# A change to a kernel

A Trainium2 kernel in raw Bass. Each change is traced through the code before it is run; then its result is given, and at the end why.

## The inputs

From the reference program:

~~~python
D_MODEL = 1024
BATCH = 1
SEQ = 128
DEPTH = 1
DEC_BATCH = 1
DEC_SEQ = 1024
PAST_LEN = 128
GRID_W = 64
D_MIX = D_MODEL
D_POOL = D_MIX // 2
POOL_WINDOWS = (2, 4, 8, 16)
POOL_GROUP = D_POOL // len(POOL_WINDOWS)
D_SSM = D_MIX - D_POOL
SSM_P = 16
SSM_G = D_SSM // SSM_P
SSM_N = 64
D_FF = 4 * D_MODEL
EPS = 1e-6
kernel_name = "hybrid_pool_s5_dit_prefix_step"
F32 = jnp.float32
_drawn_inputs = setup_inputs
def setup_inputs(seed: int = 0) -> dict:
    key = jax.random.key(seed)
    ks = iter(jax.random.split(key, 40))
    def nrm(shape, scale):
        return jax.random.normal(next(ks), shape, F32) * scale
    n_idx = jnp.arange(SSM_N, dtype=F32)
    return {
        "x_prompt": nrm((BATCH, SEQ, D_MODEL), 1.0),
        "x_sample": nrm((DEC_BATCH, DEC_SEQ, D_MODEL), 1.0),
        "state_ssm": nrm((DEC_BATCH, DEPTH, 2, SSM_G, SSM_N, 2), 0.3),
        "c": nrm((DEC_BATCH, D_MODEL), 1.0),
        "c_ctx": nrm((D_MODEL,), 1.0),
        "norm_mix": 1.0 + nrm((DEPTH, D_MODEL), 0.02),
        "norm_mlp": 1.0 + nrm((DEPTH, D_MODEL), 0.02),
        "w_ada": nrm((DEPTH, D_MODEL, 6 * D_MODEL), 0.5 * D_MODEL ** -0.5),
        "b_ada": nrm((DEPTH, 6 * D_MODEL), 0.02),
        "w_in": nrm((DEPTH, D_MODEL, D_MIX), D_MODEL ** -0.5),
        "w_out": nrm((DEPTH, D_MIX, D_MODEL), D_MIX ** -0.5),
        "pool_w": nrm((DEPTH, len(POOL_WINDOWS), POOL_GROUP, POOL_GROUP), POOL_GROUP ** -0.5),
        "pool_scale": 1.0 + nrm((DEPTH, D_POOL), 0.1),
        "ssm_a_re": -0.5 + nrm((DEPTH, 2, SSM_G, SSM_N), 0.01),
        "ssm_a_im": math.pi * n_idx + nrm((DEPTH, 2, SSM_G, SSM_N), 0.01),
        "ssm_log_dt": jax.random.uniform(next(ks), (DEPTH, 2, SSM_G), F32,
                                         math.log(1e-3), math.log(1e-1)),
        "ssm_b_re": nrm((DEPTH, 2, SSM_G, SSM_N, SSM_P), (0.5 / SSM_P) ** 0.5),
        "ssm_b_im": nrm((DEPTH, 2, SSM_G, SSM_N, SSM_P), (0.5 / SSM_P) ** 0.5),
        "ssm_c_re": nrm((DEPTH, 2, SSM_G, SSM_P, SSM_N), (0.5 / SSM_N) ** 0.5),
        "ssm_c_im": nrm((DEPTH, 2, SSM_G, SSM_P, SSM_N), (0.5 / SSM_N) ** 0.5),
        "ssm_d": nrm((DEPTH, SSM_G, SSM_P), 1.0),
        "ssm_w_glu": nrm((DEPTH, D_SSM, D_SSM), D_SSM ** -0.5),
        "w_mlp1": nrm((DEPTH, D_MODEL, D_FF), D_MODEL ** -0.5),
        "w_mlp2": nrm((DEPTH, D_FF, D_MODEL), D_FF ** -0.5),
        "norm_out": 1.0 + nrm((D_MODEL,), 0.02),
    }
def setup_inputs(seed=0):
    import zlib
    import numpy as np
    out = dict(_drawn_inputs(seed))
    spreads = {}
    factors = {'state_ssm': 4.738,
     'norm_mix': 3.119,
     'norm_mlp': 6.582,
     'pool_scale': 2.874,
     'ssm_a_re': 4.353,
     'ssm_c_re': 5.579,
     'ssm_c_im': 5.411,
     'norm_out': 2.856}
    for name, (base, spread) in spreads.items():
        noise = np.random.default_rng([zlib.crc32(name.encode()), seed]).standard_normal(out[name].shape)
        drawn = base * np.exp(spread * noise) if base else spread * noise
        out[name] = __import__('jax').numpy.asarray(drawn.astype(out[name].dtype))
    for name, factor in factors.items():
        out[name] = (out[name] * factor).astype(out[name].dtype)
    return out
~~~

## The kernel

This version passes the check below. Parts that the changes do not touch are left out, as marked.

~~~python
import concourse.bass as bass
from concourse import mybir
F32 = mybir.dt.float32
F32R = mybir.dt.float32r
ALU = mybir.AluOpType
ACT = mybir.ActivationFunctionType
P = 128
D = 1024
KB = D // P
LAT, CTX = 1024, 128
T = LAT + CTX
TT = T // P
TG = 384
NG = T // TG
# ... lines 15 to 20 stand in the diff
FC = 256
NFC = DFF // FC
ROWS, GW = 16, 64
EPS = 1e-6
MAGIC = 1.5 * 2.0 ** 23
TWO_PI = (6.28125, 1.93500518798828125e-3, 3.0199159819e-7)
PITCH = GW + 8
PADDED = 31 * PITCH + 8
FLAT_CTX = ROWS * PITCH + 8
# ... lines 30 to 35 stand in the diff
RESERVED = 16 * KBYTE + 128
def build(nc, x_prompt, x_sample, state_ssm, c, c_ctx, norm_mix, norm_mlp, w_ada, b_ada, w_in, w_out, pool_w,
          pool_scale, ssm_a_re, ssm_a_im, ssm_log_dt, ssm_b_re, ssm_b_im, ssm_c_re, ssm_c_im, ssm_d,
          ssm_w_glu, w_mlp1, w_mlp2, norm_out, inv_count, y_prompt, y_sample, new_state):
    V, S, PE, GP = nc.vector, nc.scalar, nc.tensor, nc.gpsimd
    def at(name, shape, offset, dt=F32):
        return nc.alloc_sbuf_tensor_at(name, list(shape), dt, offset=offset)
    R_X, R_W, R_RAW, R_A, R_U, R_P, R_S, R_C = (RESERVED + k * 512 for k in (0, 144, 208, 240, 304, 340, 376, 395))
# ... lines 44 to 47 left out
    RAW = [at(f"raw{i}", [P, 1024], R_RAW + i * 4 * KBYTE) for i in range(4)]
# ... lines 49 to 56 left out
    def tiny(name, shape):
        n = 4
        for x in shape[1:]:
            n *= x
        small[0] += (n + 31) // 32 * 32
        return at(name, shape, small[0] - (n + 31) // 32 * 32)
    VEC = tiny("vector_rows", [36, P])
# ... lines 64 to 70 stand in the diff
    ZI = tiny("z_im", [P, Q])
    SGN = tiny("sign", [P, 1])
    TB = tiny("b_tmp", [P, Q, SP])
    PT = [tiny(f"pow_tmp{i}", [P, 4, Q]) for i in range(2)]
    ST = tiny("state_rows", [Q, N, 2])
    STR = tiny("state_rows_split", [Q, 2, N])
    assert small[0] <= R_P
    B1 = at("b_bar", [P, Q, SP], R_C)
    PR = at("pow_re", [P, L + 1, Q], R_C + 4096)
# ... lines 80 to 86 stand in the diff
    CSG = at("c_sign", [P, 1], R_C + 10176)
    ONE = at("ones", [1, 2], R_C + 10208)
    STAT = [at(f"stat{i}", [P, TT], R_C + 10240 + 64 * i) for i in range(3)]
    H0S = at("first_states", [P, Q], R_C + 10336)
# ... lines 91 to 97 stand in the diff
    Y = [at(f"y_chunks{i}", [P, GB, CH], R_U + i * 9216) for i in range(2)]
    C1 = at("c_signed", [P, Q, SP], R_X + 54 * KBYTE)
    C2 = at("c_turned", [P, Q, SP], R_X + 58 * KBYTE)
    CS = at("c_rows", [P, 8, 3, N], R_X + 62 * KBYTE)
    TPQ = at("fold_pq", [P, 1152], R_S)
    TP, TQ = at("fold_p", [P, 576], R_S), at("fold_q", [P, 576], R_S + 2304)
# ... lines 104 to 110 stand in the diff
    CTXB = at("ctx_sums", [P, CTX], R_W + 13 * KBYTE + 512)
    RZ = at("column_sums", [P, PADDED], R_X + 44 * KBYTE)
# ... lines 113 to 119 stand in the diff
    YH = at("y_hi", [P, 4, TG], o3, F32R)
    YL = at("y_lo", [P, 4, TG], o3 + 6 * KBYTE, F32R)
    STO = at("state_out", [Q, N, 2], R_S + 9216)
    SZ = [at(f"sigmoid{i}", [P, TG], R_S + 1536 * i) for i in range(2)]
    SO = at("ssm_out", [P, TG], R_S + 3072)
# ... lines 125 to 137 left out
    BANK = [nc.alloc_psum_tensor(f"bank{i}", [P, 512], F32) for i in range(8)]
    def scratch(name, shape):
        return nc.dram_tensor(name, shape, F32, kind="Internal").ap()
    UD, YD = scratch("u_rows", (512, T)), scratch("ssm_rows", (512, T))
    GD = scratch("gates", (2, 2, D))
# ... lines 143 to 160 left out
    N_ADA0, N_IN, N_ADA2, N_HALF, N_GLU = 16, 8, 2 * (KB + 1), 4, 2
# ... lines 162 to 170 left out
    PARTS = [1, 0, 2, 3, 4, 5]
# ... lines 172 to 182 left out
    xs_v = x_sample[0].rearrange("(c j) d -> c j d", j=L)
    xp_v = x_prompt[0].rearrange("(c j) d -> j c d", j=L)
# ... lines 185 to 196 left out
    def rows(buf, r0, r1, shift=0):
# ... lines 198 to 208 left out
    def _(sp):
        def free(n):
# ... lines 211 to 221 left out
            elif m < FIRST_GLU:
                sp.wait_ge(s.ada_used, N_ADA0 + N_ADA2 + m - FIRST_ADA4 + 1)
            else:
                sp.wait_ge(s.w_split, W_GLU + m - FIRST_GLU + 1)
        def load(n, dst, src):
            free(n)
            sp.dma_start(dst, src).then_inc(raw_in[n % 4], 16)
        def load_ada(n, part, k):
            load(n, RAW[n % 4][:], ada_v[:, k, part * D:(part + 1) * D])
        def load_ada_unit(u):
            n = FIRST_ADA2 + u if u < N_ADA2 else FIRST_ADA4 + u - N_ADA2
            part, k = 2 + u // (KB + 1), u % (KB + 1)
            if k < KB:
                load_ada(n, part, k)
            else:
                load(n, RAW[n % 4][0:1, :], b_ada[:, part * D:(part + 1) * D])
# ... lines 238 to 240 left out
        def load_u(b):
# ... lines 242 to 244 left out
            for j in range(L):
                sp.dma_start(U[b][j * SP:(j + 1) * SP, :, :], ud[:, :, j * CH:(j + 1) * CH]).then_inc(u_in[b], 16)
# ... lines 247 to 249 left out
        for i in range(N_ADA0):
            load_ada(i, PARTS[i // KB], i % KB)
        for i in range(N_IN - 1):
            load_in(i)
# ... lines 254 to 261 stand in the diff
        for k, src in enumerate((ssm_c_re, ssm_c_im, ssm_c_re)):
            sp.dma_start(CS[:, :, k, :], src[0].rearrange("d (b g) p n -> (g p) (d b) n", g=8)).then_inc(s.cs_in, 16)
        for u in range(4, N_ADA2):
            load_ada_unit(u)
# ... lines 266 to 269 left out
        def store_y(b, h):
            sp.wait_ge(s.y_ev, 8 * b + 4 * (h + 1))
            g0 = b * GB + 8 * h
            for j in range(L):
                sp.dma_start(yd[:, g0:g0 + 8, j * CH:(j + 1) * CH], Y[b][j * SP:(j + 1) * SP, 8 * h:8 * h + 8, :])\
                  .then_inc(yd_w[b], 16)
        for h in range(2):
            store_y(0, h)
        sp.wait_ge(s.pooled, 4)
# ... lines 279 to 292 stand in the diff
            load(n, RAW[n % 4][:].rearrange("p (k f) -> p k f", k=2), glu_v[:, 2 * i:2 * i + 2, :])
        for i in range(2):
            n = FIRST_OUT2 + i
# ... lines 296 to 303 left out
        for g, q in enumerate((s.yr0, s.yr1, s.yr2)):
            for k in range(4):
                dst = YR[:, k, :]
                if g < 2:
                    sp.dma_start(lat_j3(dst[:, g * TG:(g + 1) * TG]), yds[:, k, 3 * g:3 * g + 3, 0:CL]).then_inc(q, 16)
                else:
                    sp.dma_start(lat_j3(dst[:, 2 * TG:LAT]), yds[:, k, 6:8, 0:CL]).then_inc(q, 16)
                    sp.dma_start(dst[:, LAT:T].rearrange("p (j c) -> p j c", c=CC), yds[:, k, :, CL:CH]).then_inc(q, 16)
# ... lines 312 to 316 left out
        with sp.Fori(0, NFC) as ch:
            for i in range(4):
                n = FIRST_MLP + i
                sp.wait_ge(s.w_split, ch * 4 + (W1 + i - 4 + 1))
                if i < 2:
                    dst, src = RAW[n % 4][:].rearrange("p (k f) -> p k f", k=4), w1_v[:, 4 * i:4 * i + 4, bass.ds(ch * FC, FC)]
                else:
                    dst, src = RAW[n % 4][:], w_mlp2[0, bass.ds(ch * FC + (i - 2) * P, P), :]
                sp.dma_start(dst, src).then_inc(raw_in[n % 4], 16)
        for t in range(TT):
            sp.wait_ge(s.y_final, t + 1)
            if t < L:
                sp.dma_start(ys_v[:, t, :], ACC[:, t, :]).then_inc(s.out_w, 16)
            else:
                for j in range(L):
                    sp.dma_start(yp_v[j], ACC[j * CC:(j + 1) * CC, t, :]).then_inc(s.out_w, 16)
# ... lines 333 to 335 left out
    def _(gp):
        GP.memset(ID[:], 0.0).then_inc(s.id_zero, 1)
        gp.wait_ge(s.id_zero, 1)
        GP.affine_select(out=ID[:], in_=ID[:], compare_op=ALU.not_equal, fill=1.0, base=0, pattern=[[-1, P]],
                         channel_multiplier=1).then_inc(s.id_ready, 1)
        gp.wait_ge(s.id_ready, 1)
        GP.memset(SGN[0:N, :], -1.0).then_inc(s.sgn_ready, 1)
        gp.wait_ge(s.sgn_ready, 1)
        GP.memset(SGN[N:P, :], 1.0).then_inc(s.sgn_ready, 1)
        gp.wait_ge(s.sgn_ready, 2)
        GP.memset(ONE[:], 1.0).then_inc(s.sgn_ready, 1)
        for t in range(TT):
            if t:
                gp.wait_ge(s.ada_used, t)
            if t < L:
                gp.dma_start(XS[t][:], xs_v[:, t, :]).then_inc(x_in[t], 16)
# ... lines 352 to 359 stand in the diff
        gp.wait_ge(s.inv_in, 16)
        gp.dma_start(INV[1][:], inv_count[1].partition_broadcast(P)).then_inc(s.inv_in, 16)
# ... lines 362 to 367 stand in the diff
            for j in range(L):
                gp.dma_start(LOC[b][j * SP:(j + 1) * SP, :, :], kv[:, :, (L - 1 - j) * SP:(L - 1 - j) * SP + P]).then_inc(loc_in[b], 16)
        def load_counts(gi):
            gp.wait_ge(s.inv_read, gi - 1)
            gp.wait_ge(s.inv_in, 16 * gi)
            gp.dma_start(INV[gi % 2][:], inv_count[gi].partition_broadcast(P)).then_inc(s.inv_in, 16)
# ... lines 374 to 376 left out
        gp.wait_ge(s.gates_w, 16 * 2)
        gp.wait_ge(s.pooled, 4)
        gp.dma_start(GB1[:].rearrange("p a d -> p (a d)"), GD[0].rearrange("a d -> (a d)").partition_broadcast(P)).then_inc(s.gb1_in, 16)
        def add_gated(i, buf):
            o_ = i % 18
            gp.wait_ge(s.ev_dve, i + 1)
            a = ACC[:, o_ // 2, (o_ % 2) * 512:(o_ % 2) * 512 + 512]
            if i:
                gp.wait_ge(s.acc, i)
            GP.tensor_tensor(a, a, buf[:], ALU.add).then_inc(s.acc, 1)
        for i in range(18):
            if i in (0, 6, 10):
                gp.wait_ge((s.acc_in0, s.acc_in1, s.acc_in2)[(0, 6, 10).index(i)], 16)
            if i == 16:
                gp.wait_ge(s.acc_ctx_in, 16 * L)
# ... lines 392 to 397 stand in the diff
        for i in range(18, B_STRAIGHT):
            add_gated(i, BT4[i % 3])
        gp.wait_ge(s.ev_dve, B_STRAIGHT)
        gp.wait_ge(s.gates_w, 16 * 4)
        gp.dma_start(GBT[:].rearrange("p a d -> p (a d)"), GD[1].rearrange("a d -> (a d)").partition_broadcast(P)).then_inc(s.gb_in, 16)
        gp.wait_ge(s.tr, 2 * TT)
        gp.dma_start(NO[:], norm_out.partition_broadcast(P)).then_inc(s.no_in, 16)
        with gp.Fori(0, NFC) as ch:
            for i in range(18):
                gp.wait_ge(s.ev_dve, ch * 18 + (B_STRAIGHT + i + 1))
                gp.wait_ge(s.acc, ch * 18 + (B_STRAIGHT + i))
                a = ACC[:, i // 2, (i % 2) * 512:(i % 2) * 512 + 512]
                GP.tensor_tensor(a, a, BT[i % 4][:], ALU.add).then_inc(s.acc, 1)
    @block.scalar
    def _(act):
        act.dma_start(LDT[:], ssm_log_dt[0].rearrange("d g -> (d g)").unsqueeze(1)).then_inc(s.dtab_in, 16)
        act.dma_start(AR[:], ssm_a_re[0].rearrange("d g n -> (d g) n")).then_inc(s.dtab_in, 16)
        act.dma_start(AI[:], ssm_a_im[0].rearrange("d g n -> (d g) n")).then_inc(s.dtab_in, 16)
        for k in range(2):
            part = PARTS[k]
            act.dma_start(BIAS0[:, k * D:(k + 1) * D], b_ada[:, part * D:(part + 1) * D]).then_inc(s.bias0_in, 16)
        for dst, top, bot in ((BX, ssm_b_re, ssm_b_im), (BY, ssm_b_im, ssm_b_re)):
            act.dma_start(dst[0:N], top[0].rearrange("d g n p -> n (d g) p")).then_inc(s.b_in, 16)
            act.dma_start(dst[N:P], bot[0].rearrange("d g n p -> n (d g) p")).then_inc(s.b_in, 16)
        act.wait_ge(s.col_ready, 1)
        S.activation(COL[:, 0:16], COL[:, 0:16], ACT.Silu).then_inc(s.silu_done, 1)
        act.wait_ge(s.dtab_in, 48)
        S.activation(DT[:], LDT[:], ACT.Exp).then_inc(s.tab_dt, 1)
        act.wait_ge(s.tab_th, 1)
        S.activation(EX[:], M1[:], ACT.Exp).then_inc(s.tab_e, 1)
        act.wait_ge(s.tab_th, 2)
        S.activation(SR[:], RT[:], ACT.Sin).then_inc(s.tab_sin, 1)
        S.activation(SH[:], RT[:], ACT.Sin, scale=0.5).then_inc(s.tab_sin, 1)
        def stats(t, src, dump, base):
            S.activation(dump, src, ACT.Square, accum_out=STAT[0][:, t:t + 1]).then_inc(s.sq, 1)
            act.wait_ge(s.sq, base + t + 1)
            S.activation(STAT[1][:, t:t + 1], STAT[0][:, t:t + 1], ACT.Sqrt, bias=EPSB[:], scale=1.0 / D).then_inc(s.root, 1)
# ... lines 435 to 471 left out
        for part in range(2):
# ... lines 473 to 491 left out
        def project(a):
# ... lines 493 to 498 left out
            if i < 4:
                if i >= 2:
                    act.wait_ge(uds[i - 2], 16)
                dst = PROJ[i % 2]
                if g < 2:
                    S.activation(dst[:, 3 * g:3 * g + 3, 0:CL], lat_j3(src), ACT.Copy).then_inc(s.in_ev, 1)
                else:
                    S.activation(dst[:, 6:8, 0:CL], lat_j3(src[:, 0:256]), ACT.Copy).then_inc(s.in_part, 1)
                    S.activation(dst[:, :, CL:CH], src[:, 256:384].rearrange("p (j c) -> p j c", c=CC), ACT.Copy).then_inc(s.in_ev, 1)
                    act.wait_ge(s.in_ev, a + 1)
                    act.wait_ge(s.in_part, i + 1)
                    act.dma_start(UD[i * P:(i + 1) * P, :].rearrange("p (j c) -> p j c", c=CH), dst[:]).then_inc(uds[i], 16)
            else:
                dst = POOL[:, i - 4, :]
                dl = dst[:, 0:LAT].rearrange("p (c j) -> p j c", j=L)
                if g < 2:
                    S.activation(dl[:, 3 * g:3 * g + 3, :], lat_j3(src), ACT.Copy).then_inc(s.in_ev, 1)
                else:
                    S.activation(dl[:, 6:8, :], lat_j3(src[:, 0:256]), ACT.Copy).then_inc(s.in_part, 1)
                    S.activation(dst[:, LAT:T].rearrange("p (c j) -> p j c", j=L),
                                 src[:, 256:384].rearrange("p (j c) -> p j c", c=CC), ACT.Copy).then_inc(s.in_ev, 1)
# ... lines 520 to 536 stand in the diff
                for k in WB_AT.get((i, g), ()):
                    turned_wb(k)
            if i + 2 < N_IN:
# ... lines 540 to 544 left out
        for p_ in range(16, 32):
# ... lines 546 to 553 left out
        def pad(gi):
            if gi == 0:
                act.wait_ge(s.pad_zero, 1)
                act.wait_ge(s.in_part, 8)
                act.wait_ge(s.in_ev, 24)
            else:
                act.wait_ge(s.pad_read, gi)
            S.activation(pad_rows, POOL[:, gi, 0:LAT].rearrange("p (r c) -> p r c", c=GW), ACT.Copy).then_inc(s.pad_act, 1)
            S.activation(pad_ctx, POOL[:, gi, LAT:T], ACT.Copy).then_inc(s.pad_act, 1)
        n_half = [0]
        def ada_row(part, hf):
            n = n_half[0]
            n_half[0] += 1
            row = ROW2[0 if part < 4 else 1]
            act.wait_ge(s.ada_used, N_ADA0 + (KB + 1) * (part - 1))
            if n:
                act.wait_ge(s.gates_w if n in (1, 2, 7) else s.cols2, {1: 16, 2: 32, 7: 48}.get(n, n - 2))
            for i in range(2):
                S.activation(row[:, 256 * i:256 * i + 256], BANK[4 + part % 2][64 * hf + 32 * i:64 * hf + 32 * i + 2, 0:256], ACT.Copy)\
# ... lines 573 to 579 stand in the diff
            S.activation(ADA[3 if part == 3 else 2][:, :, 4 * hf:4 * hf + 4], cols, ACT.Copy).then_inc(s.acts, 1)
        def kernels_out(b):
            for i in range(8):
                act.wait_ge(s.kk_mm, 8 * b + i + 1)
                S.activation(KK[b][:, 2 * i:2 * i + 2].rearrange("p g e c -> p (g e c)"), BANK[6 + i % 2][0:SP, 0:480], ACT.Copy)\
                 .then_inc(s.kk_ready, 1)
        def y_out(b, i):
            act.wait_ge(s.y_mm, 8 * b + i + 1)
            S.activation(Y[b][:, 2 * i:2 * i + 2, :].rearrange("p g c -> p (g c)"), BANK[i % 4][:, 0:2 * CH], ACT.Gelu_apprx_tanh)\
             .then_inc(s.y_ev, 1)
        pad(0)
        for hf in range(2):
# ... lines 592 to 604 stand in the diff
            act.wait_ge(s.map_mm, NG * (i // NG + 1))
            S.activation(POOL[:, i // NG, i % NG * TG:(i % NG + 1) * TG], BANK[i % 4][:, 0:TG], ACT.Copy,
                         scale=COL[:, 32 + i // NG:33 + i // NG]).then_inc(s.map_ev, 1)
# ... lines 608 to 610 left out
        for g in range(NG):
            S.activation(XH[:, 0:4, g * TG:(g + 1) * TG], POOL[:, :, g * TG:(g + 1) * TG], ACT.Copy).then_inc(s.mix_hi, 1)
# ... lines 613 to 616 left out
        act.wait_ge(s.yd_w0, 16 * 2 * L)
        kernels_out(1)
        for hf in range(2):
            ada_row(4, hf)
            ada_col(4, hf)
        for hf in range(2):
# ... lines 623 to 627 left out
        act.wait_ge(s.cx_h, 2)
        for g, q in enumerate((s.yr0, s.yr1, s.yr2)):
            act.wait_ge(q, 16 * (8 if g == 2 else 4))
            S.activation(y_split(g)[0], YR[:, :, g * TG:(g + 1) * TG], ACT.Copy).then_inc(s.y_split_hi, 1)
# ... lines 632 to 634 left out
        for g in range(NG):
            for m in range(4):
# ... lines 637 to 639 left out
                S.activation(SZ[a % 2][:], BANK[a % 4][:, 0:TG], ACT.Sigmoid).then_inc(s.ev_act, 1)
# ... lines 641 to 663 left out
        def act_chunk(ch, last=False):
            for i in range(6):
# ... lines 666 to 670 left out
                S.activation(RL[i % 2][:], BANK[i % 4][:, 0:TG], ACT.Relu).then_inc(s.ev_act, 1)
# ... lines 672 to 683 left out
    def _(dve):
        count = [0]
        def then(ins):
            count[0] += 1
            ins.then_inc(s.dve, 1)
            dve.wait_ge(s.dve, count[0])
        tt, ts, stt = V.tensor_tensor, V.tensor_scalar, V.scalar_tensor_tensor
        then(V.memset(PR[:, 0, :], 1.0))
        V.memset(PI[:, 0, :], 0.0).then_inc(s.tabs, 1)
        V.memset(EPSB[:], EPS).then_inc(s.tabs, 1)
# ... lines 694 to 696 left out
        V.tensor_copy(COL[:], BANK[7][:, 0:36]).then_inc(s.col_ready, 1)
# ... lines 698 to 701 left out
        V.tensor_scalar(KT[:], KT[:], MAGIC, None, ALU.subtract).then_inc(s.tab_th, 1)
# ... lines 703 to 705 left out
        then(stt(RT[:], KT[:], -TWO_PI[2], RT[:], ALU.mult, ALU.add))
        ts(RT[:], RT[:], 3.1415925, -3.1415925, ALU.min, ALU.max).then_inc(s.tab_th, 1)
        dve.wait_ge(s.tab_sin, 2)
        then(tt(C0[:], SH[:], SH[:], ALU.mult))
        then(ts(C0[:], C0[:], -2.0, 1.0, ALU.mult, ALU.add))
# ... lines 711 to 725 stand in the diff
        then(tt(TAB[:, 3, 0:N], M3[:], RD[:], ALU.mult))
        V.tensor_copy(TAB[:, :, N:P], TAB[:, :, 0:N]).then_inc(s.tabs, 1)
        def to_state(b, d, h):
            gs = slice(b * GB + 8 * h, b * GB + 8 * h + 8)
            q0 = d * G + gs.start
            out = WB[b][:, d, 8 * h:8 * h + 8, :].rearrange("n g (j p) -> n g j p", p=SP)
            powers = [t_[:, L - 1::-1, q0:q0 + 8] if d == 0 else t_[:, 0:L, q0:q0 + 8] for t_ in (PR, PI)]
# ... lines 733 to 739 left out
            tt(out, out, tmp, ALU.add).then_inc(s.wbt, 1)
            dve.wait_ge(s.wbt, 4 * b + 2 * d + h + 1)
        def from_state(b, d, h):
            q0 = d * G + b * GB + 8 * h
            out = CA[b][:, d, 8 * h:8 * h + 8, :].rearrange("n g (j p) -> n g j p", p=SP)
            powers = [t_[:, 1:L + 1, q0:q0 + 8] if d == 0 else t_[:, L:0:-1, q0:q0 + 8] for t_ in (PR, PI)]
# ... lines 746 to 752 left out
            tt(out, out, tmp, ALU.add).then_inc(s.ca_ready, 1)
            dve.wait_ge(s.ca_ready, 4 * b + 2 * d + h + 1)
        def normed(t, src, dst, base):
            dve.wait_ge(s.root, base + t + 1)
            then(V.reciprocal(STAT[2][:, t:t + 1], STAT[1][:, t:t + 1]))
            ts(dst, src, STAT[2][:, t:t + 1], None, ALU.mult).then_inc(s.xn, 1)
        def affine(t, ht, ada, base):
            cond = 0 if t < L else 1
            dve.wait_ge(s.tr, base + t + 1)
            if base + t >= 2:
                dve.wait_ge(s.h_lo, base + t - 1)
# ... lines 764 to 806 left out
        tt(BY[:], BY[:], TB[:], ALU.add).then_inc(s.tabs, 1)
# ... lines 808 to 811 left out
        for k in range(4):
# ... lines 813 to 815 left out
            else:
                V.tensor_copy(ADA[1][:, :, 4 * (k - 2):4 * (k - 2) + 4], cols).then_inc(s.ada0, 1)
# ... lines 818 to 822 left out
            round_lo(t, HT0, 0)
            if t < 2:
                split_lo(t, FIRST_IN + t)
# ... lines 826 to 903 stand in the diff
            if gi == 0:
                dve.wait_ge(s.rz_zero, 1)
            src = PAD0
            for st in range(gi + 1):
                back, ahead = halves(st)
                ext = w // 2 - (1 << st)
                if st < gi:
                    lo, hi = 8 - ext, FLAT_CTX + CTX + ext
                    ins = tt(PB[st % 2][:, lo:hi], src[:, lo - back:hi - back], src[:, lo + ahead:hi + ahead], ALU.add)
                else:
# ... lines 914 to 917 left out
                    ins = tt(CTXB[:], src[:, lo - back:hi - back], src[:, lo + ahead:hi + ahead], ALU.add)
                if st == 0:
                    ins.then_inc(s.pad_read, 1)
# ... lines 921 to 925 left out
            for st in range(gi + 1):
                back, ahead = halves(st)
                ext = w // 2 - (1 << st)
                dst = PB[st % 2]
# ... lines 930 to 938 left out
            tt(lat_in, rows(src, 0, ROWS), lat_in, ALU.subtract).then_inc(s.pooled, 1)
            dve.wait_ge(s.pooled, gi + 1)
        def gate_out(i):
            o_ = i % 18
            cond = 0 if o_ // 2 < L else 1
            dve.wait_ge(s.mm_dve, i + 1)
            if i >= 3:
                dve.wait_ge(s.acc, i - 2)
            gate, buf = (GB1, BT3) if i < 18 else (GBT, BT4)
            tt(buf[i % 3][:], BANK[i % 4][:], gate[:, cond, (o_ % 2) * 512:(o_ % 2) * 512 + 512], ALU.mult).then_inc(s.ev_dve, 1)
        dve.wait_ge(s.pe_small, 3)
        V.tensor_copy(H0S[:], BANK[6][:, 4 * Q:5 * Q]).then_inc(s.h0_ready, 1)
        dve.wait_ge(s.h_lo, TT)
# ... lines 952 to 960 left out
                to_state(1, d, h)
        split_lo(4, FIRST_IN + 4)
        for p_ in range(1, 16, 2):
# ... lines 964 to 971 stand in the diff
        for d in range(2):
            for h in range(2):
                from_state(0, d, h)
# ... lines 975 to 981 left out
        for g in range(NG):
            cols = slice(g * TG, (g + 1) * TG)
            dve.wait_ge(s.mix_hi, g + 1)
            tt(XL[:, 0:4, cols], POOL[:, :, cols], XH[:, 0:4, cols].bitcast(F32), ALU.subtract).then_inc(s.mix_pool, 1)
# ... lines 986 to 988 left out
        for h in range(2):
            from_state(1, 1, h)
        dve.wait_ge(s.st_act, 24)
# ... lines 992 to 1004 stand in the diff
            split_lo(W_GLU + w, FIRST_GLU + w)
        for g in range(NG):
            dve.wait_ge(s.y_split_hi, g + 1)
            tt(y_split(g)[1], YR[:, :, g * TG:(g + 1) * TG], y_split(g)[0].bitcast(F32), ALU.subtract).then_inc(s.y_split, 1)
# ... lines 1009 to 1011 left out
        for g in range(NG):
            cols = slice(g * TG, (g + 1) * TG)
            for m in range(4):
# ... lines 1015 to 1020 left out
                tt(XL[:, 4 + m, cols], SO[:], XH[:, 4 + m, cols].bitcast(F32), ALU.subtract).then_inc(s.mix_ready, 1)
# ... lines 1022 to 1041 left out
        dve.wait_ge(s.h_lo, 2 * TT)
# ... lines 1043 to 1065 left out
        def chunk(ch, last=False):
# ... lines 1067 to 1087 left out
    def _(pe):
        mm = PE.matmul
# ... lines 1090 to 1106 left out
        for part in range(2):
# ... lines 1108 to 1163 left out
        def states(i):
            b, d, g0 = i // 16, i % 2, 2 * (i % 16 // 2)
# ... lines 1166 to 1186 left out
        for p_ in range(16, 32):
            states(p_)
        for b in range(8):
# ... lines 1190 to 1194 left out
            PE.transpose(BANK[6 + b % 2][:, P:2 * P], CS[:, b, 1:3, :].rearrange("p k n -> p (k n)"), ID[:]).then_inc(s.c_mm, 1)
        def ada_unit2(u):
            part, k = 2 + u // (KB + 1), u % (KB + 1)
            n = FIRST_ADA2 + u if u < N_ADA2 else FIRST_ADA4 + u - N_ADA2
            raw_landed(pe, n)
            if k == 0 and part == 4:
                pe.wait_ge(s.gates_w, 16 * 2)
            if k == 0 and part == 5:
                pe.wait_ge(s.acts, 2)
            cv = COL[:, 0:16].rearrange("p (a k) -> p a k", a=2)[:, :, k % KB]
            for j in range(4):
                o = BANK[4 + part % 2][32 * j:32 * j + 2, 0:256]
                if k < KB:
                    last = mm(o, cv, RAW[n % 4][:, 256 * j:256 * j + 256], start=(k == 0), stop=False, skip_group_check=True)
                else:
                    last = mm(o, ONE[:], RAW[n % 4][0:1, 256 * j:256 * j + 256], start=False, stop=True, skip_group_check=True)
            last.then_inc(s.ada_used, 1)
        def ada_turn(part):
            for hf in range(2):
# ... lines 1214 to 1220 stand in the diff
                pe.wait_ge(s.ca_ready, 4 * (b + 1))
                if b == 0:
                    pe.wait_ge(s.dd_ready, 1)
# ... lines 1224 to 1226 left out
            for n in range(2):
# ... lines 1228 to 1231 left out
                mm(o[:, 112:128], B1[:, G + g, :], C1[:, G + g, :], start=False, stop=False, skip_group_check=True)
                mm(o[:, 112:128], B1[:, g, :], C1[:, g, :], start=False, stop=False, skip_group_check=True)
                mm(o[:, 112:128], ID[0:SP, 0:SP], DD[:, g, :], start=False, stop=True, skip_group_check=True)
                last = mm(o[:, 128:240], B1[:, g, :], CA[b][:, 0, gl, 0:112], start=False, stop=True, skip_group_check=True)
            last.then_inc(s.kk_mm, 1)
# ... lines 1237 to 1243 stand in the diff
                pe.wait_ge(s.st_act, 24)
            else:
                pe.wait_ge(s.ev_dve, (17, 18, 15, 16)[i])
            for n in range(2):
# ... lines 1248 to 1256 stand in the diff
            gi, g = i // NG, i % NG
            if i >= 4:
                pe.wait_ge(s.map_ev, i - 3)
# ... lines 1260 to 1266 left out
            else:
                mm(lat_j3(out[:, 0:256]), PWS[:, gi, :], lat[:, 6:8, :], start=True, stop=True)
                last = mm(out[:, 256:384].rearrange("p (j c) -> p j c", c=CC), PWS[:, gi, :],
                          src[:, LAT:T].rearrange("p (c j) -> p j c", j=L), start=True, stop=True)
            last.then_inc(s.map_mm, 1)
        for u in range(KB + 1):
# ... lines 1273 to 1280 stand in the diff
        pe.wait_ge(s.pw_in, 16)
        for i in range(12):
            channel_map(i)
# ... lines 1284 to 1308 left out
        pe.wait_ge(s.cx_h, 2)
        pe.wait_ge(s.kk_ready, 16)
        PE.transpose(BANK[6][0:Q, 0:P], FIN[:], ID[:]).then_inc(s.fin_mm, 1)
# ... lines 1312 to 1404 left out
~~~

## The check

Each version is built for the chip and then run in the instruction-level simulator with its race detector on. The run must end, and the outputs must be finite and agree with the reference within bounds. A version can fail by a data race, a semaphore race, a deadlock, NaN or inf, wrong values, a read of memory that it has not written, or a refusal by the build. The simulator fills memory that was never written with NaN and refuses most reads of bytes that still belong to an earlier tile.

## Change 1, to the kernel above

~~~diff
--- before.py
+++ after.py
@@ -15,6 +15,8 @@
 L = 8
 CL, CC = LAT // L, CTX // L
 CH = CL + CC
+NR, NK = 16, CH // 16
+KL = CL // 16
 G, N, SP = 32, 64, 16
 Q = 2 * G
 DFF = 4 * D
@@ -30,6 +32,8 @@
 FLAT = FLAT_CTX + CTX + 8
 GB = G // 2
 KK_AT = 5
+SPLIT_AT = (3, 11, 18)
+GATE_AT = (0, 1, 2, 3, 5, 6, 7, 8, 9, 10, 11, 13, 15, 17, 18, 19, 20, 21)
 WB_AT = {(1, 0): (0, 1), (1, 1): (2, 3), (1, 2): (4, 5), (2, 0): (6, 7),
          (3, 0): (8, 9), (3, 1): (10, 11), (3, 2): (12, 13), (4, 0): (14, 15)}
 KBYTE = 1024
@@ -64,7 +68,7 @@
     LDT = tiny("log_dt", [Q, 1])
     DT = tiny("dt", [Q, 1])
     AR, AI, EX, TH, KT, RT = (tiny(n, [Q, N]) for n in ("a_re", "a_im", "growth", "angle", "turns", "rest"))
-    SR, SH, C0, NR, DEN, RD = (tiny(n, [Q, N]) for n in ("sine", "half_sine", "cosine", "nom", "den", "rden"))
+    SR, SH, C0, NUM, DEN, RD = (tiny(n, [Q, N]) for n in ("sine", "half_sine", "cosine", "nom", "den", "rden"))
     M1, M2, M3, M4 = (tiny(f"m{i}", [Q, N]) for i in range(4))
     TAB = tiny("tables", [Q, 4, P])
     ZR, ZS, ZT, ZU = (tiny(n, [P, Q]) for n in ("z_re", "z_im_signed", "z_re_signed", "z_im_neg"))
@@ -80,7 +84,6 @@
     PI = at("pow_im", [P, L + 1, Q], R_C + 6400)
     ID = at("identity", [P, P], R_C + 8704)
     AQ = at("a8_im_signed", [P, Q], R_C + 9216)
-    FIN = at("ctx_final", [P, Q], R_C + 9472)
     ADA = [at(f"ada_cols{i}", [P, 2, KB], R_C + 9728 + 64 * i) for i in range(4)]
     COL = at("vector_cols", [P, 36], R_C + 9984)
     EPSB = at("eps", [P, 1], R_C + 10144)
@@ -91,7 +94,9 @@
     PROJ = [at(f"proj{i}", [P, L, CH], R_U + 9216 + i * 4608) for i in range(2)]
     WB = [at("to_state_a", [P, 2, GB, P], R_A), at("to_state_b", [P, 2, GB, P], R_W + 16 * KBYTE)]
     U = [at(f"u_chunks{i}", [P, GB, CH], R_U + i * 9216) for i in range(2)]
-    H = [at("states_a", [P, 2, GB, CH], R_P), at("states_b", [P, 2, GB, CH], R_X + 18 * KBYTE)]
+    H = [at("states_a", [P, G, NR, NK], R_P), at("states_b", [P, G, NR, NK], R_X + 18 * KBYTE)]
+    E = [at("block_sums_a", [P, G, NK], R_S + 7680), at("block_sums_b", [P, G, NK], R_X + 72448)]
+    FIN = at("ctx_final", [P, Q], R_C + 9472)
     CA = [at("from_state_a", [P, 2, GB, P], R_X), at("from_state_b", [P, 2, GB, P], R_P)]
     LOC = [at("local_a", [P, GB, P], R_X + 36 * KBYTE), at("local_b", [P, GB, P], R_X + 54 * KBYTE)]
     KK = [at("kernels_a", [SP, GB, 15, SP], R_W + 16 * KBYTE), at("kernels_b", [SP, GB, 15, SP], R_A + 20 * KBYTE)]
@@ -104,7 +109,7 @@
     AR_, AI_ = ([at(f"a{8 << i}_{n}", [P, Q], R_S + 4608 + 512 * (i - 1) + 256 * k) for i in range(1, 7)]
                 for k, n in enumerate(("re", "im_signed")))
     DD = at("d_diag", [SP, G, SP], R_S + 7680)
-    ROW2 = [at("ada_row2_0", [2, 512], R_X + 16 * KBYTE), at("ada_row2_1", [2, 512], R_X + 70 * KBYTE)]
+    ROW2 = [at("ada_row2_0", [2, 512], R_X + 16 * KBYTE)[0:2, :], at("ada_row2_1", [34, 512], R_S + 7680)[32:34, :]]
     POOL = at("pool_in", [P, 4, T], R_A + 14336)
     PWS = at("pool_w_sb", [P, 4, P], R_W + 13 * KBYTE + 1024)
     PAD0 = at("padded", [P, FLAT], R_W + 8 * KBYTE)
@@ -113,7 +118,6 @@
     PB = [at("sums0", [P, PADDED], R_A), at("sums1", [P, PADDED], R_X + 62 * KBYTE)]
     INV = [at("inv_count_b0", [P, T], R_A + 8960), at("inv_count_b1", [P, T], R_W)]
     GB1 = at("gate_b_first", [P, 2, D], R_X + 62 * KBYTE)
-    PS_, QS_ = (at(f"last_{n}", [P, 2, GB], R_S + 512 * k) for k, n in enumerate("pq"))
     ACC = at("acc", [P, TT, D], R_A)
     o3 = R_A + 36 * KBYTE
     YR = at("y_rows", [P, 4, T], R_P)
@@ -254,8 +258,6 @@
         load_u(0)
         load_in(N_IN - 1)
         load_u(1)
-        sp.wait_ge(s.h_lo, TT)
-        sp.dma_start(DD[:].rearrange("p g c -> p (g c)"), ssm_d[0].rearrange("g p -> (g p)").partition_broadcast(SP)).then_inc(s.dd_in, 16)
         for u in range(4):
             load_ada_unit(u)
         sp.wait_ge(s.in_mm, 24)
@@ -279,14 +281,7 @@
         sp.dma_start(ACC[:, 0:3, :], xs_v[:, 0:3, :]).then_inc(s.acc_in0, 16)
         sp.wait_ge(s.mix_pool, NG)
         sp.dma_start(ACC[:, 3:5, :], xs_v[:, 3:5, :]).then_inc(s.acc_in1, 16)
-        for u in range(N_ADA2, N_ADA2 + 10):
-            load_ada_unit(u)
-        sp.wait_ge(s.loc_in1, 16 * L)
-        sp.dma_start(ACC[:, 5:L, :], xs_v[:, 5:L, :]).then_inc(s.acc_in2, 16)
-        sp.wait_ge(s.yd_w0, 16 * 2 * L)
-        for j in range(L):
-            sp.dma_start(ACC[j * CC:(j + 1) * CC, L, :], xp_v[j]).then_inc(s.acc_ctx_in, 16)
-        for u in range(N_ADA2 + 10, 2 * N_ADA2):
+        for u in range(N_ADA2, 2 * N_ADA2):
             load_ada_unit(u)
         for i in range(N_GLU):
             n = FIRST_GLU + i
@@ -352,8 +347,11 @@
             else:
                 for j in range(L):
                     gp.dma_start(XS[t][j * CC:(j + 1) * CC, :], xp_v[j]).then_inc(x_in[t], 16)
-        gp.wait_ge(s.dd_in, 16)
-        GP.tensor_tensor(DD[:], DD[:], ID[0:SP, 0:SP].unsqueeze(1).to_broadcast([SP, G, SP]), ALU.mult).then_inc(s.dd_ready, 1)
+        def skip_weights():
+            gp.wait_ge(s.cx_h, 1)
+            gp.dma_start(DD[:].rearrange("p g c -> p (g c)"), ssm_d[0].rearrange("g p -> (g p)").partition_broadcast(SP)).then_inc(s.dd_in, 16)
+            gp.wait_ge(s.dd_in, 16)
+            GP.tensor_tensor(DD[:], DD[:], ID[0:SP, 0:SP].unsqueeze(1).to_broadcast([SP, G, SP]), ALU.mult).then_inc(s.dd_ready, 1)
         gp.wait_ge(s.st_mm, 16)
         gp.dma_start(INV[0][:], inv_count[0].partition_broadcast(P)).then_inc(s.inv_in, 16)
         gp.wait_ge(s.in_mm, 24)
@@ -362,6 +360,7 @@
         GP.memset(PAD0[:], 0.0).then_inc(s.pad_zero, 1)
         GP.memset(RZ[:], 0.0).then_inc(s.rz_zero, 1)
         gp.dma_start(PWS[:], pool_w[0].rearrange("i c d -> c i d")).then_inc(s.pw_in, 16)
+        skip_weights()
         def turn_local(b):
             gp.wait_ge(s.kk_ready, 8 * (b + 1))
             kv = KK[b][:].rearrange("p g e c -> p g (e c)")
@@ -392,6 +391,12 @@
             add_gated(i, BT3[i % 3])
             if i == KK_AT:
                 turn_local(1)
+            if i == KK_AT + 2:
+                gp.wait_ge(s.loc_in1, 16 * L)
+                gp.dma_start(ACC[:, 5:L, :], xs_v[:, 5:L, :]).then_inc(s.acc_in2, 16)
+                gp.wait_ge(s.yd_w0, 16 * 2 * L)
+                for j in range(L):
+                    gp.dma_start(ACC[j * CC:(j + 1) * CC, L, :], xp_v[j]).then_inc(s.acc_ctx_in, 16)
         gp.wait_ge(s.cx_h, 2)
         gp.wait_ge(s.y_mm, 16)
         gp.dma_start(GBT[:].rearrange("p a d -> p (a d)"), GD[0].rearrange("a d -> (a d)").partition_broadcast(P)).then_inc(s.gb_in, 16)
@@ -520,17 +525,11 @@
         def states_out(i):
             b, d, g0 = i // 16, i % 2, 2 * (i % 16 // 2)
             act.wait_ge(s.st_mm, i + 1)
-            src = BANK[4 + i % 4 if b == 0 else i % 4][:, 0:2 * CH].rearrange("p (g c) -> p g c", g=2)
-            hs = H[b][:, d, g0:g0 + 2, :]
-            o = d * G + b * GB + g0
-            if d == 0:
-                S.activation(hs[:, :, 1:CL], src[:, :, 0:CL - 1], ACT.Copy).then_inc(s.st_part, 1)
-                S.activation(hs[:, :, CL + 1:CH], src[:, :, CL:CH - 1], ACT.Copy).then_inc(s.st_part, 1)
-                S.activation(FIN[:, o:o + 2].unsqueeze(2), src[:, :, CH - 1:CH], ACT.Copy).then_inc(s.st_act, 1)
-            else:
-                S.activation(hs[:, :, CL - 1:0:-1], src[:, :, 1:CL], ACT.Copy).then_inc(s.st_part, 1)
-                S.activation(hs[:, :, CH - 1:CL:-1], src[:, :, CL + 1:CH], ACT.Copy).then_inc(s.st_part, 1)
-                S.activation(FIN[:, o:o + 2].unsqueeze(2), src[:, :, CL:CL + 1], ACT.Copy).then_inc(s.st_act, 1)
+            src = BANK[4 + i % 4 if b == 0 else i % 4][:, 0:2 * CH].rearrange("p (g k r) -> p g r k", g=2, r=NR)
+            q = d * GB + g0
+            body, edge = (src[:, :, 0:NR - 1, :], src[:, :, NR - 1, :]) if d == 0 else (src[:, :, NR - 1:0:-1, :], src[:, :, 0, :])
+            S.activation(H[b][:, q:q + 2, 1:NR, :], body, ACT.Copy).then_inc(s.st_part, 1)
+            S.activation(E[b][:, q:q + 2, :], edge, ACT.Copy).then_inc(s.st_act, 1)
         for i in range(N_IN):
             for g in range(NG):
                 project(NG * i + g)
@@ -573,7 +572,7 @@
                  .then_inc(s.row2, 1)
             if part in (2, 5):
                 act.wait_ge(s.row2, 2 * (n + 1))
-                act.dma_start(GD[0 if part == 2 else 1, :, hf * 512:hf * 512 + 512], row[:]).then_inc(s.gates_w, 16)
+                act.dma_start(GD[0 if part == 2 else 1, :, hf * 512:hf * 512 + 512], row).then_inc(s.gates_w, 16)
         def ada_col(part, hf):
             act.wait_ge(s.cols2, 2 * (part - 3) + hf + 1)
             cols = BANK[4 + part % 2][:, 256 + 8 * hf:264 + 8 * hf].rearrange("p (k a) -> p a k", a=2)
@@ -592,13 +591,13 @@
             ada_row(2, hf)
         pad(1)
         kernels_out(0)
+        pad(2)
         for hf in range(2):
             ada_row(3, hf)
             ada_col(3, hf)
-        pad(2)
+        pad(3)
         for i in range(8):
             y_out(0, i)
-        pad(3)
         for w in range(2):
             split_hi(W_OUT1 + w, FIRST_OUT1 + w)
         for i in range(12):
@@ -711,15 +710,15 @@
         dve.wait_ge(s.tab_e, 1)
         then(tt(TAB[:, 0, 0:N], EX[:], C0[:], ALU.mult))
         then(tt(TAB[:, 1, 0:N], EX[:], SR[:], ALU.mult))
-        then(ts(NR[:], TAB[:, 0, 0:N], 1.0, None, ALU.subtract))
+        then(ts(NUM[:], TAB[:, 0, 0:N], 1.0, None, ALU.subtract))
         then(tt(M1[:], AR[:], AR[:], ALU.mult))
         then(tt(M2[:], AI[:], AI[:], ALU.mult))
         then(tt(DEN[:], M1[:], M2[:], ALU.add))
         then(V.reciprocal(RD[:], DEN[:]))
-        then(tt(M1[:], NR[:], AR[:], ALU.mult))
+        then(tt(M1[:], NUM[:], AR[:], ALU.mult))
         then(tt(M2[:], TAB[:, 1, 0:N], AI[:], ALU.mult))
         then(tt(M3[:], TAB[:, 1, 0:N], AR[:], ALU.mult))
-        then(tt(M4[:], NR[:], AI[:], ALU.mult))
+        then(tt(M4[:], NUM[:], AI[:], ALU.mult))
         then(tt(M1[:], M1[:], M2[:], ALU.add))
         then(tt(M3[:], M3[:], M4[:], ALU.subtract))
         then(tt(TAB[:, 2, 0:N], M1[:], RD[:], ALU.mult))
@@ -826,78 +825,98 @@
         def states_out(i):
             b, d, g0 = i // 16, i % 2, 2 * (i % 16 // 2)
             dve.wait_ge(s.st_mm, i + 1)
-            src = BANK[4 + i % 4][:, 0:2 * CH].rearrange("p (g c) -> p g c", g=2)
-            hs = H[b][:, d, g0:g0 + 2, :]
-            o = d * G + b * GB + g0
-            then(V.tensor_copy(hs[:, :, CL - 1:0:-1], src[:, :, 1:CL]))
-            then(V.tensor_copy(hs[:, :, CH - 1:CL:-1], src[:, :, CL + 1:CH]))
-            V.tensor_copy(FIN[:, o:o + 2].unsqueeze(2), src[:, :, CL:CL + 1]).then_inc(s.st_dve, 1)
+            src = BANK[4 + i % 4][:, 0:2 * CH].rearrange("p (g k r) -> p g r k", g=2, r=NR)
+            q = d * GB + g0
+            then(V.tensor_copy(H[b][:, q:q + 2, 1:NR, :], src[:, :, NR - 1:0:-1, :]))
+            V.tensor_copy(E[b][:, q:q + 2, :], src[:, :, 0, :]).then_inc(s.st_dve, 1)
         def power_chain():
             then(V.tensor_copy(AQ[0:N, :], PI[0:N, L, :]))
             then(ts(AQ[N:P, :], PI[N:P, L, :], -1.0, None, ALU.mult))
+            sr, si = (v.rearrange("p (d b g) -> p d b g", d=2, b=2) for v in (PR[:, L, :], AQ[:]))
             for i in range(6):
-                (sr, si), (dr, di) = powers[-1], (AR_[i][:], AI_[i][:])
+                dr, di = AR_[i][:], AI_[i][:]
+                if i == 0:
+                    dr, di = (v.rearrange("p (b d g) -> p d b g", d=2, b=2) for v in (dr, di))
                 then(tt(dr, sr, sr, ALU.mult))
                 then(tt(di, si, si, ALU.mult))
                 then(tt(dr, dr, di, ALU.subtract))
                 then(tt(di, sr, si, ALU.mult))
                 then(ts(di, di, 2.0, None, ALU.mult))
-                powers.append((dr, di))
-        powers = [(PR[:, L, :], AQ[:])]
-        def fold(b, level, g0, ng, src, dst):
-            gs = slice(g0, g0 + ng)
-            n = len(range(dst.start, dst.stop, dst.step))
-            s_, d_ = H[b][:, :, gs, src], H[b][:, :, gs, dst]
-            p_, q_ = (t_[:, 0:2 * ng * n].rearrange("p (d g c) -> p d g c", d=2, g=ng) for t_ in (TP, TQ))
-            ga = slice(b * GB + g0, b * GB + g0 + ng)
-            ar, ai = (t_.rearrange("p (d g) -> p d g", d=2)[:, :, ga].unsqueeze(3).to_broadcast([P, 2, ng, n])
-                      for t_ in powers[level])
-            tt(q_[0:N], s_[N:P], ai[N:P], ALU.mult).then_inc(s.dve, 1)
-            tt(q_[N:P], s_[0:N], ai[0:N], ALU.mult).then_inc(s.dve, 1)
-            tt(p_, s_, ar, ALU.mult).then_inc(s.dve, 1)
+                sr, si = AR_[i][:], AI_[i][:]
+        def fold(b, level, q0, nq, src, dst):
+            nr, nk = src.shape[2], src.shape[3]
+            n = nq * nr * nk
+            p_, q_ = (t_[:, 0:n].rearrange("p (q r k) -> p q r k", q=nq, r=nr) for t_ in (TP, TQ))
+            if level == 0:
+                o = q0 // GB * G + b * GB + q0 % GB
+                ar, ai = PR[:, L, o:o + nq], AQ[:, o:o + nq]
+            else:
+                ar, ai = (t_[level - 1][:, b * G + q0:b * G + q0 + nq] for t_ in (AR_, AI_))
+            ar, ai = (v.unsqueeze(2).unsqueeze(3).to_broadcast([P, nq, nr, nk]) for v in (ar, ai))
+            tt(q_[0:N], src[N:P], ai[N:P], ALU.mult).then_inc(s.dve, 1)
+            tt(q_[N:P], src[0:N], ai[0:N], ALU.mult).then_inc(s.dve, 1)
+            tt(p_, src, ar, ALU.mult).then_inc(s.dve, 1)
             count[0] += 3
             dve.wait_ge(s.dve, count[0])
-            tt(d_, d_, p_, ALU.add).then_inc(s.dve, 1)
+            tt(dst, dst, p_, ALU.add).then_inc(s.dve, 1)
             count[0] += 1
             dve.wait_ge(s.dve, count[0])
-            return tt(d_, d_, q_, ALU.add)
+            return tt(dst, dst, q_, ALU.add)
         def scan(b, between):
             hb = H[b]
             step = [0]
-            def folded(ins):
-                then(ins)
+            def up(level, q0, nq, src, dst):
+                then(fold(b, level, q0, nq, hb[:, q0:q0 + nq, src, :], hb[:, q0:q0 + nq, dst, :]))
                 between(step[0])
                 step[0] += 1
-            for d in range(2):
-                then(V.tensor_copy(hb[:, d, :, 0], H0S[:, d * G + b * GB:d * G + (b + 1) * GB]))
-            then(V.memset(hb[:, :, :, CL], 0.0))
-            for k in range(4):
-                folded(fold(b, 0, 4 * k, 4, slice(1, CH - 2, 2), slice(2, CH - 1, 2)))
-            for k in range(2):
-                folded(fold(b, 1, 8 * k, 8, slice(2, CH - 5, 4), slice(4, CH - 3, 4)))
-            folded(fold(b, 2, 0, GB, slice(4, CH - 11, 8), slice(8, CH - 7, 8)))
-            folded(fold(b, 3, 0, GB, slice(8, CL - 23, 16), slice(16, CL - 15, 16)))
-            then(V.memset(hb[:, :, :, CL], 0.0))
-            for i in range(3):
-                w = 16 << i
-                folded(fold(b, 4 + i, 0, GB, slice(0, CL - 15 - w, 16), slice(w, CL - 15, 16)))
-            folded(fold(b, 3, 0, GB, slice(0, CL + 1, 16), slice(8, CL + 9, 16)))
-            folded(fold(b, 2, 0, GB, slice(0, CH - 7, 8), slice(4, CH - 3, 8)))
-            for k in range(2):
-                folded(fold(b, 1, 8 * k, 8, slice(0, CH - 3, 4), slice(2, CH - 1, 4)))
-            for k in range(4):
-                fold(b, 0, 4 * k, 4, slice(0, CH - 1, 2), slice(1, CH, 2)).then_inc(s.filled, 1)
-                dve.wait_ge(s.filled, 4 * b + k + 1)
+            def edge(level, q0, nq, r):
+                then(fold(b, level, q0, nq, hb[:, q0:q0 + nq, r:r + 1, :], E[b][:, q0:q0 + nq, :].unsqueeze(2)))
                 between(step[0])
                 step[0] += 1
-            end = hb[:, :, :, CH - 1]
-            fin, arv, aqv = (v.rearrange("p (d g) -> p d g", d=2)[:, :, b * GB:(b + 1) * GB] for v in (FIN[:], PR[:, L, :], AQ[:]))
-            then(tt(PS_[:], end, arv, ALU.mult))
-            then(tt(QS_[0:N], end[N:P], aqv[N:P], ALU.mult))
-            then(tt(QS_[N:P], end[0:N], aqv[0:N], ALU.mult))
-            then(tt(fin, fin, PS_[:], ALU.add))
-            tt(fin, fin, QS_[:], ALU.add).then_inc(s.cx_h, 1)
-            dve.wait_ge(s.cx_h, b + 1)
+            def across(level, d, src, dst):
+                z = hb[:, d * GB:(d + 1) * GB, 0:1, :]
+                then(fold(b, level, d * GB, GB, z[:, :, :, src], z[:, :, :, dst]))
+                between(step[0])
+                step[0] += 1
+            for q0 in range(0, G, 8):
+                up(0, q0, 8, slice(1, 14, 2), slice(2, 15, 2))
+            for d in range(2):
+                edge(0, d * GB, GB, 15)
+            for d in range(2):
+                up(1, d * GB, GB, slice(2, 11, 4), slice(4, 13, 4))
+            edge(1, 0, G, 14)
+            up(2, 0, G, slice(4, 5, 1), slice(8, 9, 1))
+            edge(2, 0, G, 12)
+            edge(3, 0, G, 8)
+            ctx_end = E[b][:, :, KL:NK].rearrange("p (d g) k -> p d (g k)", d=2)
+            then(V.tensor_copy(FIN[:].rearrange("p (d g) -> p d g", d=2)[:, :, b * GB:(b + 1) * GB], ctx_end))
+            then(V.memset(hb[:, :, 0, KL:NK], 0.0))
+            for d in range(2):
+                h0 = H0S[:, d * G + b * GB:d * G + (b + 1) * GB].unsqueeze(2)
+                z, e = hb[:, d * GB:(d + 1) * GB, 0, :], E[b][:, d * GB:(d + 1) * GB, :]
+                then(V.tensor_copy(z[:, :, 0:1] if d == 0 else z[:, :, KL - 1:KL], h0))
+                ins = V.tensor_copy(z[:, :, 1:KL], e[:, :, 0:KL - 1]) if d == 0 else V.tensor_copy(z[:, :, 0:KL - 1], e[:, :, 1:KL])
+                if d == 0:
+                    then(ins)
+                else:
+                    ins.then_inc(s.cx_h, 1)
+                    dve.wait_ge(s.cx_h, b + 1)
+            for i in range(3):
+                w = 1 << i
+                across(4 + i, 0, slice(0, KL - w), slice(w, KL))
+                across(4 + i, 1, slice(w, KL), slice(0, KL - w))
+            up(3, 0, G, slice(0, 1, 1), slice(8, 9, 1))
+            up(2, 0, G, slice(0, 9, 8), slice(4, 13, 8))
+            for d in range(2):
+                up(1, d * GB, GB, slice(0, 13, 4), slice(2, 15, 4))
+            for h in range(2):
+                for d in range(2):
+                    q0 = d * GB + 8 * h
+                    ins = fold(b, 0, q0, 8, hb[:, q0:q0 + 8, 0:15:2, :], hb[:, q0:q0 + 8, 1:16:2, :])
+                    ins.then_inc(s.filled, 1)
+                    dve.wait_ge(s.filled, 4 * b + 2 * h + d + 1)
+                    between(step[0])
+                    step[0] += 1
         def pool_window(gi):
             w = 2 << gi
             dve.wait_ge(s.pad_act, 2 * (gi + 1))
@@ -964,8 +983,8 @@
             states_out(p_)
         dve.wait_ge(s.st_act, 8)
         def beside_first(k):
-            if k in (1, 5, 11):
-                w = 5 + (1, 5, 11).index(k)
+            if k in SPLIT_AT:
+                w = 5 + SPLIT_AT.index(k)
                 split_lo(w, FIRST_IN + w)
         scan(0, beside_first)
         dve.wait_ge(s.c_ready, 16)
@@ -992,13 +1011,13 @@
         dve.wait_ge(s.gb1_in, 16)
         dve.wait_ge(s.yd_w0, 16 * 2 * L)
         def beside_second(k):
-            if k < 18:
-                gate_out(k)
+            if k in GATE_AT:
+                gate_out(GATE_AT.index(k))
         scan(1, beside_second)
+        dve.wait_ge(s.gates_w, 16 * 4)
         dve.wait_ge(s.fin_mm, 1)
         V.tensor_copy(STO[:], BANK[6][0:Q, 0:P].rearrange("q (r n) -> q n r", r=2)).then_inc(s.fin_ready, 1)
         dve.wait_ge(s.acts, 4)
-        dve.wait_ge(s.gates_w, 16 * 4)
         for cond in range(2):
             then(stt(ADA[2][:, cond, :], ADA[2][:, cond, :], 1.0, COL[:, 24:32], ALU.add, ALU.mult))
         for w in range(2):
@@ -1214,7 +1233,9 @@
                 pe.wait_ge(s.row2, 4 * (part - 2) + 2 * (hf + 1))
                 for i in range(4):
                     o = 256 + 8 * hf + 2 * i
-                    last = PE.transpose(BANK[4 + part % 2][:, o:o + 2], ROW2[0 if part < 4 else 1][:, i * P:(i + 1) * P], ID[0:2, 0:2])
+                    r0 = 0 if part < 4 else 32
+                    last = PE.transpose(BANK[4 + part % 2][:, o:o + 2], ROW2[0 if part < 4 else 1][:, i * P:(i + 1) * P],
+                                        ID[r0:r0 + 2, r0:r0 + 2])
                 last.then_inc(s.cols2, 1)
         def kernel_pair(b, i):
             if i == 0:
@@ -1237,7 +1258,7 @@
         def y_pair(b, i):
             if i == 0:
                 pe.wait_ge(loc_in[b], 16 * L)
-            pe.wait_ge(s.filled, 4 * b + i // 2 + 1)
+            pe.wait_ge(s.filled, 4 * b + 2 * (i // 4) + 2)
             if i >= 4:
                 pe.wait_ge(s.y_ev, 8 * b + i - 3)
             elif b == 0:
@@ -1248,9 +1269,8 @@
                 g = 2 * i + n
                 o = BANK[i % 4][:, n * CH:(n + 1) * CH]
                 mm(o, LOC[b][:, g, :], U[b][:, g, :], start=True, stop=False, skip_group_check=True)
-                mm(o, CA[b][:, 0, g, :], H[b][:, 0, g, :], start=False, stop=False, skip_group_check=True)
-                mm(o[:, 0:CL], CA[b][:, 1, g, :], H[b][:, 1, g, CL - 1::-1], start=False, stop=True, skip_group_check=True)
-                last = mm(o[:, CL:CH], CA[b][:, 1, g, :], H[b][:, 1, g, CH - 1:CL - 1:-1], start=False, stop=True,
+                mm(o, CA[b][:, 0, g, :], H[b][:, g, :, :].rearrange("p r k -> p k r"), start=False, stop=False, skip_group_check=True)
+                last = mm(o, CA[b][:, 1, g, :], H[b][:, GB + g, NR - 1::-1, :].rearrange("p r k -> p k r"), start=False, stop=True,
                           skip_group_check=True)
             last.then_inc(s.y_mm, 1)
         def channel_map(i):
@@ -1273,8 +1293,8 @@
             ada_unit2(u)
         for i in range(8):
             kernel_pair(0, i)
-        for u in range(KB + 1, N_ADA2):
-            ada_unit2(u)
+            ada_unit2(KB + 1 + i)
+        ada_unit2(2 * KB + 1)
         ada_turn(3)
         for i in range(8):
             y_pair(0, i)
~~~

### Trace

1. The diff, in order.
 - Constants NR=16, NK=144/16=9, KL=128/16=8, SPLIT_AT, GATE_AT.
 - Table NR becomes NUM.
 - FIN's declaration moves.
 - H becomes [P,32,16,9]; E is new, [P,32,9].
 - ROW2[1] moves to partitions 32-33 at R_S+7680; PS_/QS_ go.
 - The DD load moves from SP to GpSimd after `cx_h` 1.
 - ACC loads 5:8 and 8 move from SP to GpSimd at i==7.
 - Both `states_out` copies, the power chain, fold and scan are rewritten.
 - pad(2) and pad(3) move earlier.
 - The `gates_w` 64 wait moves ahead of the STO copy.
 - ada_turn, `y_pair` and the kernel/ada interleave on PE change.

2. Space. H is 32*16*9*4 = 18432 bytes, which equals R_P's 36*512. H[1] ends at R_X+36K. E is 1152 bytes. E[1] spans R_X+72448..73600 under R_X's end of 73728, and PB[1] ends at 63488+8960 = 72448, exactly where E[1] starts. GB1 ends at 71680. E[0] spans R_S+7680..8832; AR_/AI_ end at 4608+3072 = 7680. ROW2[1] ends at 9728, R_S's end. All fit.

3. TP/TQ hold 576 elements. Folds: 8*7*9=504, 16*9=144, 16*3*9=432, 32*9=288, 32*2*9=576, 16*4*9=576, 8*8*9=576. None exceeds it.

4. Layout. Source column is 16k+r. Forward: H[r]=x[r-1] for r=1..15, E=x[15]. Backward: `NR - 1:0:-1` gives 15..1 into H[1..15], so H[r']=x[16-r'], E=x[0]. Each has 15 rows.

5. Up sweep. Level 0 adds rows 1,3..13 into 2,4..14 and row 15 into E. Level 1 adds 2,6,10 into 4,8,12 and row 14 into E. Level 2 adds 4 into 8 and row 12 into E; level 3 adds row 8 into E. E then covers 2, 4, 8 and 16 terms. Row 0 is unread so far, so no NaN is taken up.

6. Is row 0 complete before use? Block 8 is memset. Forward gets h0 at k=0 and E[0:7] at 1..7; backward gets h0 at k=7 and E[1:8] at 0..6. All nine are written. `across` with w=1,2,4 uses powers A^16, A^32, A^64, and products finish before the in-place add because of the count wait. The down sweep fills 8, then 4 and 12, then 2,6,10,14, then the odd rows. The context block's total goes to FIN before any carry, correct for a zero start.

7. Powers. AR_[0] is written through "(b d g) -> p d b g", so flat offset b*32+d*16+g matches `b * G + q0`. Level 0 reads `q0 // GB * G + b * GB + q0 % GB`, and its calls stay inside one direction. Level 6 indexes AR_[5], the last entry. The multiplies with shifted output have both inputs on N:P or both on 0:N, so inputs share a quadrant.

8. y_pair. Forward column 16k+r reads H[r]; backward reads H[15-r]=x[r+1], the following chunk. `filled` goes 1,2 for h=0 in both directions, 3,4 for h=1. Pair i asks for 2*(i//4)+2, so i=3 (g 6,7) needs 2 and i=4 needs 4. Output is [P,144] against a moving [P,9,16]: same count, different dimensions. The Trainium skill does not say that these must match; operand patterns are step/count pairs, so this remains a builder risk only.

9. DD. Could its DMA overwrite E[0] in use? The last E[0] reads are FIN's copy and the z copies; the final one carries `cx_h`, after which GpSimd issues the DMA. `dd_in` then `dd_ready` gate PE's kernel pair. Could `cx_h` 1 wait on GpSimd? scan(0) reaches it after step 11, asking only for raw weight splits at 3 and 11; split 7 at step 18 is also free of DD. No cycle appears.

10. Earlier `cx_h` 2. Consumers: GpSimd also waits `y_mm` 16, which needs filled 8. PE reads FIN, finished. ACT waits the yr loads next, which follow all second-half outputs, so SZ does not hit live TP. The lines before those loads are partly left out.

11. ROW2[1]. ACT writes it after `yd_w0`, long after E[0]. DD occupies partitions 0-15, disjoint from 32-33. STO covers partitions 0-63 at R_S+9216, so it overlaps columns 384..511 of the row. Is the row still being read? The part 5 DMAs are its last readers, and `gates_w` 64 now precedes the STO copy. Part 4's transposes are counted by cols2 before later rows. The transpose uses rows 32-33 with ID[32:34,32:34], an identity; its row tile differs from the ada matmuls in the same bank, but `row2` shows those were complete first.

12. ACC. Tiles 5..7 are R_A+20K..32K over POOL (to 32K) and KK[1] (20K..35K). At i=6 GpSimd waited acc_in1, issued after mix_pool 3; `loc_in1` frees KK[1]. Tile 8 lies on Y[0]; `yd_w0` 256 frees it. `acc_in2` is needed at i=10 and acc_ctx at 16, both issued at i=7. SP's ada loads no longer sit behind these waits.

13. GATE_AT. Scan steps: 12 up, 6 across, 2+2+4 down = 26; 18 entries end at 21. gate_out(10) at step 11 needs acc 8, incremented before the i==7 block. gate_out(11) needs acc 9, which needs kernels and loc 1; from_state(1) precedes scan(1). SPLIT_AT's three entries are below 26.

14. Pads. pad(2) needs pad_read 2 from window 1, pad(3) pad_read 3 from window 2. y_pair(0,4) needs y_out, now behind pad(3). If DVE waited y_mm 8 before window 2 there would be a cycle; the lines between the windows are left out. kernels_out(0) still precedes both pads, so turn_local(0) does not block. The interleave on PE covers units 9..16 and 17, in bank 5 beside kernels in 6 and 7.

15. ACT's H copy signals only `st_part`, its E copy `st_act`. The Trainium skill gives ScalarE a strict FIFO queue, so `st_act` 8 or 24 covers both. NUM replaces every printed use of the table NR.

16. No printed line gives a fault. The riskiest new access is STO over the row buffer, closed by `dve.wait_ge(s.gates_w, 16 * 4)`. What remains is pad ordering against unprinted DVE lines and the builder's view of the reshaped matmul operand and the size-one merge in `ctx_end`. The forecast is a pass.

Verdict before the run: it passes the check (chance of passing: 77 in 100).

### Result

The version passed the check. It also gave the right result on a Trainium2 chip.

## Why change 1 passed

A near version failed with a data race:

~~~text
RaceCondition: Single-core race (core 0)
WRITE(state_out_181) without proper synchronization with prior op READ(ada_row2_1_166) that updates gates_w to 64, but this WRITE only waited on gates_w >= 48. The prior op is SDMA packets on HWDGE queue of Activation (qActDynamicHW) engines 0,1 (#16 on engine 0).
Prior Instruction I-1345 : ACT DMACopy wait:S[row2]>=16 out=[dt.float32@gates_set+2560:[[1024, 2], [1, 512]]] in=[dt.float32@ada_row2_1_166_set+16384:[[512, 2], [1, 512]]] queue=qActDynamicHW mode=Copy oob_is_err=True cce_op=AluOpType.bypass single_packet=False ant_dge_precooked=True  update:S[gates_w]+=16
[cut]
~~~

From that version to this one:

~~~diff
--- before.py
+++ after.py
@@ -1015,8 +1015,8 @@
                 gate_out(GATE_AT.index(k))
         scan(1, beside_second)
+        dve.wait_ge(s.gates_w, 16 * 4)
         dve.wait_ge(s.fin_mm, 1)
         V.tensor_copy(STO[:], BANK[6][0:Q, 0:P].rearrange("q (r n) -> q n r", r=2)).then_inc(s.fin_ready, 1)
         dve.wait_ge(s.acts, 4)
-        dve.wait_ge(s.gates_w, 16 * 4)
         for cond in range(2):
             then(stt(ADA[2][:, cond, :], ADA[2][:, cond, :], 1.0, COL[:, 24:32], ALU.add, ALU.mult))
~~~

The easiest place to break is the copy into `STO`. `STO` is [64, 64, 2] fp32 at `R_S + 9216`, bytes 9216 to 9728 of partitions 0 to 63. `ROW2[1]` now covers bytes 7680 to 9728 of partitions 32 and 33, so columns 384 to 511 of the gate row share bytes with it.

The last readers of that row are ACT's part 5 transfers, `act.dma_start(GD[0 if part == 2 else 1, ...], row)`. The last one is `n` = 7, whose wait `2 * (n + 1)` is the `S[row2]>=16` in the message, and its completion takes `gates_w` to 64. `dve.wait_ge(s.gates_w, 16 * 4)` stands before the copy, so the read has ended.

In the near version that wait came after the copy, behind `acts`. The message names exactly this pair: a write of `state_out` against the read of `ada_row2_1` by I-1345, with only `gates_w >= 48` covered. `fin_mm` speaks of PE's transpose of `FIN`, not of this transfer.

The message shows the deciding rule: unless something else orders the write behind the transfer's read, a transfer's source may be overwritten only after a wait for its full completion count.

The new scan holds because row 0 receives all nine blocks before `across` reads it, and each `fold` waits for its products before adding.

The trace in hindsight. The forecast was right, and step 11 decided it: it found columns 384 to 511 shared and closed them with the moved wait, which the near run confirms. Recounts agree: 12 + 6 + 8 = 26 scan steps, at most 576 elements per fold, `E[1]` at 72448 to 73600. The run settles step 8's doubt about the [9, 16] operand against 144 output columns, step 14's doubt about pad order, and step 16's about `ctx_end`. Steps 10 and 14 rested partly on left-out lines. Step 11 left out that `DD` also shares bytes with `STO` on partitions 0 to 15; `pe.wait_ge(s.kk_ready, 16)` before the transpose that raises `fin_mm` closes that.

To carry over. When a buffer is moved over another's bytes, intersect both byte range and partitions, then check that the full completion wait for the old buffer's last DMA read stands before the first overwriting instruction, not merely later on the same engine.
